# Tail of the encoder: the second half of the PLE projection moves ahead of the last gate slab, with its last row parked in SBUF

A Trainium2 kernel in raw Bass, reviewed for correctness before it was run.

## The reference

~~~python
import math
import jax, jax.numpy as jnp
from jax import lax
import numpy as np
D_MODEL = 1024
BATCH = 1
SEQ = 256
DEPTH = 1
DEC_BATCH = 1
DEC_SEQ = 1024
PAST_LEN = 128
GLA_HEADS = 4
GLA_DK = D_MODEL // 8
GLA_DV = D_MODEL // 4
GLA_QK_W = GLA_HEADS * GLA_DK
GLA_V_W = GLA_HEADS * GLA_DV
GLA_RANK = 16
GLA_TAU = 16.0
GLA_CHUNK = 64
DILATED_GROUPS = ((128, 1), (512, 4), (2048, 16))
N_GROUPS = len(DILATED_GROUPS)
ATT_HEADS = 4
ATT_HD = 128
ATT_W = N_GROUPS * ATT_HEADS * ATT_HD
ATT_OUT_W = ATT_HEADS * ATT_HD
ATT_QBLOCK = 64
NEG_INF = -1e30
D_FF = 4 * D_MODEL
PLE_DIM = 256
RMS_EPS = 1e-6
IN_SIZES = (GLA_QK_W, GLA_QK_W, GLA_V_W, GLA_V_W, GLA_RANK, GLA_RANK,
            ATT_W, ATT_W, ATT_W, D_MODEL, D_MODEL)
D_IN = sum(IN_SIZES)
kernel_name = "hybrid_gla_dilated_attn_encoder"
def _split_points():
    pts, acc = [], 0
    for s in IN_SIZES[:-1]:
        acc += s
        pts.append(acc)
    return pts
def rms_norm(x, g):
    xf = x.astype(jnp.float32)
    y = xf * lax.rsqrt(jnp.mean(xf * xf, axis=-1, keepdims=True) + RMS_EPS)
    return (y * g.astype(jnp.float32)).astype(x.dtype)
def alibi_slopes(n):
    return 2.0 ** (-8.0 * jnp.arange(1, n + 1, dtype=jnp.float32) / n)
def gla_direction(q, k, v, log_a, strict):
    B_, L, H, Dk = q.shape
    Dv = v.shape[-1]
    nc = L // GLA_CHUNK
    def chunks(t):
        return jnp.moveaxis(t.reshape(B_, nc, GLA_CHUNK, H, t.shape[-1]), 1, 0)
    b = jnp.cumsum(chunks(log_a), axis=2)
    tri = jnp.tril(jnp.ones((GLA_CHUNK, GLA_CHUNK), dtype=bool), k=-1 if strict else 0)
    def step(S, inp):
        qc, kc, vc, bc = inp
        qe = qc * jnp.exp(bc)
        ke = kc * jnp.exp(-bc)
        A = jnp.einsum('bthk,bshk->bhts', qe, ke)
        A = jnp.where(tri, A, 0.0)
        o = jnp.einsum('bhts,bshv->bthv', A, vc) + jnp.einsum('bthk,bhkv->bthv', qe, S)
        bl = bc[:, -1]
        S = jnp.exp(bl)[..., None] * S + jnp.einsum(
            'bshk,bshv->bhkv', kc * jnp.exp(bl[:, None] - bc), vc)
        return S, o
    S0 = jnp.zeros((B_, H, Dk, Dv), jnp.float32)
    _, o = lax.scan(step, S0, (chunks(q), chunks(k), chunks(v), b))
    return jnp.moveaxis(o, 0, 1).reshape(B_, L, H, Dv)
def dilated_group(q, k, v, slopes, dilation, half):
    B_, L, H, Dh = q.shape
    Ls = L // dilation
    N = B_ * dilation
    def to_sub(t):
        return t.reshape(B_, Ls, dilation, H, Dh).transpose(0, 2, 1, 3, 4).reshape(N, Ls, H, Dh)
    qs, ks, vs = to_sub(q), to_sub(k), to_sub(v)
    nb = -(-Ls // ATT_QBLOCK)
    Lp = nb * ATT_QBLOCK
    KB = ATT_QBLOCK + 2 * half
    qs = jnp.pad(qs, ((0, 0), (0, Lp - Ls), (0, 0), (0, 0)))
    kpad = ((0, 0), (half, Lp - Ls + half), (0, 0), (0, 0))
    ks = jnp.pad(ks, kpad)
    vs = jnp.pad(vs, kpad)
    qb = qs.reshape(N, nb, ATT_QBLOCK, H, Dh)
    kidx = jnp.arange(nb)[:, None] * ATT_QBLOCK + jnp.arange(KB)[None, :]
    kb = ks[:, kidx]
    vb = vs[:, kidx]
    rel = jnp.arange(ATT_QBLOCK)[:, None] - (jnp.arange(KB)[None, :] - half)
    dist = jnp.abs(rel)
    key_pos = kidx - half
    key_valid = (key_pos >= 0) & (key_pos < Ls)
    mask = (dist <= half)[None] & key_valid[:, None, :]
    s = jnp.einsum('njqhd,njkhd->njhqk', qb, kb) * (Dh ** -0.5)
    s = s - slopes[:, None, None] * (dilation * dist).astype(jnp.float32)[None]
    s = jnp.where(mask[None, :, None], s, NEG_INF)
    lse = jax.nn.logsumexp(s, axis=-1)
    p = jnp.exp(s - lse[..., None])
    o = jnp.einsum('njhqk,njkhd->njqhd', p, vb).reshape(N, Lp, H, Dh)[:, :Ls]
    lse = jnp.swapaxes(lse, 2, 3).reshape(N, Lp, H)[:, :Ls]
    o = o.reshape(B_, dilation, Ls, H, Dh).transpose(0, 2, 1, 3, 4).reshape(B_, L, H, Dh)
    lse = lse.reshape(B_, dilation, Ls, H).transpose(0, 2, 1, 3).reshape(B_, L, H)
    return o, lse
def encoder_layer(x, p, norm_mix_g, w_in, gla_wa2_f, gla_ba_f, gla_wa2_b, gla_ba_b,
                  gla_norm_g, attn_qnorm_g, attn_knorm_g, w_branch_a, w_branch_b, w_out,
                  norm_mlp_g, w_mlp1, w_mlp2, norm_ple_g, w_ple_gate, w_ple_proj):
    B_, L, _ = x.shape
    f32 = jnp.float32
    h = rms_norm(x, norm_mix_g)
    z = h @ w_in
    gq, gk, gv, gg, gaf, gab, aq, ak, av, gate_a, gate_b = jnp.split(z, _split_points(), axis=-1)
    q = gq.reshape(B_, L, GLA_HEADS, GLA_DK).astype(f32)
    k = gk.reshape(B_, L, GLA_HEADS, GLA_DK).astype(f32) * (GLA_DK ** -0.5)
    v = gv.reshape(B_, L, GLA_HEADS, GLA_DV).astype(f32)
    la_f = (jax.nn.log_sigmoid(gaf.astype(f32) @ gla_wa2_f.astype(f32) + gla_ba_f.astype(f32))
            / GLA_TAU).reshape(B_, L, GLA_HEADS, GLA_DK)
    la_b = (jax.nn.log_sigmoid(gab.astype(f32) @ gla_wa2_b.astype(f32) + gla_ba_b.astype(f32))
            / GLA_TAU).reshape(B_, L, GLA_HEADS, GLA_DK)
    o_f = gla_direction(q, k, v, la_f, False)
    o_b = jnp.flip(gla_direction(jnp.flip(q, 1), jnp.flip(k, 1), jnp.flip(v, 1),
                                 jnp.flip(la_b, 1), True), 1)
    o_a = rms_norm(o_f + o_b, gla_norm_g).reshape(B_, L, GLA_V_W)
    o_a = o_a * jax.nn.silu(gg.astype(f32))
    y_a = o_a.astype(x.dtype) @ w_branch_a
    qa = rms_norm(aq.reshape(B_, L, N_GROUPS, ATT_HEADS, ATT_HD).astype(f32),
                  attn_qnorm_g[:, None, :])
    ka = rms_norm(ak.reshape(B_, L, N_GROUPS, ATT_HEADS, ATT_HD).astype(f32),
                  attn_knorm_g[:, None, :])
    va = av.reshape(B_, L, N_GROUPS, ATT_HEADS, ATT_HD).astype(f32)
    slopes = alibi_slopes(N_GROUPS * ATT_HEADS).reshape(N_GROUPS, ATT_HEADS)
    outs, lses = [], []
    for gi, (win, dil) in enumerate(DILATED_GROUPS):
        o_g, lse_g = dilated_group(qa[:, :, gi], ka[:, :, gi], va[:, :, gi], slopes[gi],
                                   dil, win // (2 * dil))
        outs.append(o_g)
        lses.append(lse_g)
    wts = jax.nn.softmax(jnp.stack(lses, 0), axis=0)
    o_att = jnp.sum(wts[..., None] * jnp.stack(outs, 0), axis=0).reshape(B_, L, ATT_OUT_W)
    y_b = o_att.astype(x.dtype) @ w_branch_b
    merged = jax.nn.sigmoid(gate_a) * y_a + jax.nn.sigmoid(gate_b) * y_b
    x = x + merged @ w_out
    h2 = rms_norm(x, norm_mlp_g)
    x = x + jnp.square(jax.nn.relu(h2 @ w_mlp1)) @ w_mlp2
    hp = rms_norm(x, norm_ple_g)
    x = x + jax.nn.sigmoid(hp @ w_ple_gate) * (p @ w_ple_proj)
    return x
def setup_inputs(seed: int = 0) -> dict:
    key = jax.random.key(seed)
    ks = jax.random.split(key, 24)
    f32 = jnp.float32
    def nrm(k, shape, scale):
        return jax.random.normal(k, shape, f32) * scale
    def gain(k, shape):
        return 1.0 + 0.05 * jax.random.normal(k, shape, f32)
    return {
        "x_prompt": nrm(ks[0], (BATCH, SEQ, D_MODEL), 1.0),
        "x_sample": nrm(ks[1], (DEC_BATCH, DEC_SEQ, D_MODEL), 1.0),
        "p_prompt": nrm(ks[2], (DEPTH, BATCH, SEQ, PLE_DIM), 1.0),
        "p_sample": nrm(ks[3], (DEPTH, DEC_BATCH, DEC_SEQ, PLE_DIM), 1.0),
        "norm_mix_g": gain(ks[4], (D_MODEL,)),
        "w_in": nrm(ks[5], (D_MODEL, D_IN), D_MODEL ** -0.5),
        "gla_wa2_f": nrm(ks[6], (GLA_RANK, GLA_QK_W), GLA_RANK ** -0.5),
        "gla_ba_f": nrm(ks[7], (GLA_QK_W,), 0.1),
        "gla_wa2_b": nrm(ks[8], (GLA_RANK, GLA_QK_W), GLA_RANK ** -0.5),
        "gla_ba_b": nrm(ks[9], (GLA_QK_W,), 0.1),
        "gla_norm_g": gain(ks[10], (GLA_DV,)),
        "attn_qnorm_g": gain(ks[11], (N_GROUPS, ATT_HD)),
        "attn_knorm_g": gain(ks[12], (N_GROUPS, ATT_HD)),
        "w_branch_a": nrm(ks[13], (GLA_V_W, D_MODEL), GLA_V_W ** -0.5),
        "w_branch_b": nrm(ks[14], (ATT_OUT_W, D_MODEL), ATT_OUT_W ** -0.5),
        "w_out": nrm(ks[15], (D_MODEL, D_MODEL), D_MODEL ** -0.5),
        "norm_mlp_g": gain(ks[16], (D_MODEL,)),
        "w_mlp1": nrm(ks[17], (D_MODEL, D_FF), D_MODEL ** -0.5),
        "w_mlp2": nrm(ks[18], (D_FF, D_MODEL), D_FF ** -0.5),
        "norm_ple_g": gain(ks[19], (D_MODEL,)),
        "w_ple_gate": nrm(ks[20], (D_MODEL, D_MODEL), D_MODEL ** -0.5),
        "w_ple_proj": nrm(ks[21], (PLE_DIM, D_MODEL), PLE_DIM ** -0.5),
    }
def reference(x_prompt, x_sample, p_prompt, p_sample, norm_mix_g, w_in, gla_wa2_f, gla_ba_f,
              gla_wa2_b, gla_ba_b, gla_norm_g, attn_qnorm_g, attn_knorm_g, w_branch_a,
              w_branch_b, w_out, norm_mlp_g, w_mlp1, w_mlp2, norm_ple_g, w_ple_gate,
              w_ple_proj):
    y_prompt = x_prompt
    y_sample = x_sample
    for i in range(DEPTH):
        y_prompt = encoder_layer(y_prompt, p_prompt[i], norm_mix_g, w_in, gla_wa2_f, gla_ba_f,
                                 gla_wa2_b, gla_ba_b, gla_norm_g, attn_qnorm_g, attn_knorm_g,
                                 w_branch_a, w_branch_b, w_out, norm_mlp_g, w_mlp1, w_mlp2,
                                 norm_ple_g, w_ple_gate, w_ple_proj)
        y_sample = encoder_layer(y_sample, p_sample[i], norm_mix_g, w_in, gla_wa2_f, gla_ba_f,
                                 gla_wa2_b, gla_ba_b, gla_norm_g, attn_qnorm_g, attn_knorm_g,
                                 w_branch_a, w_branch_b, w_out, norm_mlp_g, w_mlp1, w_mlp2,
                                 norm_ple_g, w_ple_gate, w_ple_proj)
    return (y_prompt, y_sample)
_drawn_inputs = setup_inputs
def setup_inputs(seed=0):
    import zlib
    import numpy as np
    out = dict(_drawn_inputs(seed))
    spreads = {}
    factors = {'gla_ba_f': 5.698,
     'gla_ba_b': 5.756,
     'gla_norm_g': 3.433,
     'attn_qnorm_g': 8.0,
     'attn_knorm_g': 8.0,
     'norm_ple_g': 26.935}
    for name, (base, spread) in spreads.items():
        noise = np.random.default_rng([zlib.crc32(name.encode()), seed]).standard_normal(out[name].shape)
        drawn = base * np.exp(spread * noise) if base else spread * noise
        out[name] = __import__('jax').numpy.asarray(drawn.astype(out[name].dtype))
    for name, factor in factors.items():
        out[name] = (out[name] * factor).astype(out[name].dtype)
    return out
~~~

## The kernel before

This version passed the check below.

Parts that the change does not touch are left out, as marked.

~~~python
from contextlib import ExitStack
import concourse.bass as bass
from concourse import mybir
ALU = mybir.AluOpType
ACT = mybir.ActivationFunctionType
F32 = mybir.dt.float32
FR = mybir.dt.float32r
U8 = mybir.dt.uint8
I32 = mybir.dt.int32
P = 128
MAP_BYTES = 212832
EPS = 1e-6
MASKED = 1e32
class Chain:
    def __init__(self):
        self.n, self.base = 0, 0
    def value(self):
        self.n += 1
        return self.base + self.n + 1
    def enter(self, i, per):
        self.before, self.per, self.n = self.n, per, 0
        self.base = self.base + self.before + i * per
# ... lines 23 to 25 left out
def encoder(nc, a, out_p, out_s):
    D = a["x_sample"].shape[2]
    TS, TP = a["x_sample"].shape[1], a["x_prompt"].shape[1]
    T = TS + TP
    KT = D // P
    NT = T // P
    H = 4
    DK, DV = 128, 256
    RANK = a["gla_wa2_f"].shape[0]
    CHUNKS = [(0, 512), (512, 512), (1024, 256)]
    FF = a["w_mlp1"].shape[1]
    PLE = a["p_sample"].shape[3]
    BLK = NT
    C_GQ = 0
    C_GK = C_GQ + H * DK
    C_GV = C_GK + H * DK
    C_GG = C_GV + H * DV
    C_LR = C_GG + H * DV
    C_AQ = C_LR + 2 * RANK
    C_AK = C_AQ + 3 * H * P
    C_AV = C_AK + 3 * H * P
    C_GATE = C_AV + 3 * H * P
    SLOTS = 18
    N_HEAD = 1
    N_REST = N_HEAD + H * SLOTS
    REST = 2 * KT - 3 * H
    N_C1 = N_REST + REST
    N_C2 = N_C1 + 2 * KT
    N_D = N_C2 + KT
    N_P0, N_G, N_P1 = N_D, N_D + 1, N_D + 1 + KT
    def w_slot(n):
        return (n + (n >= N_D)) % 2
    def slab_chunks(n):
        return 3 * n
    with ExitStack() as ctx:
        first = {}
        def sem(name, start=1):
            s = ctx.enter_context(nc.semaphore(name))
            first[s] = start
            return s
        base = (nc.sbuf_base + 31) // 32 * 32
        ctx.enter_context(nc.sbuf_tensor("whole_map", [P, MAP_BYTES // 4], F32))
        ROW = T * 4
        O_HLO = KT * ROW
        O_WHI = 2 * KT * ROW
        O_WLO = O_WHI + 8192
        O_RAW = O_WLO + 8192
        O_WORK = O_RAW + 4096
        O_SMALL = O_WORK + 18 * ROW
        def at(name, shape, dt, off):
            return nc.alloc_sbuf_tensor_at(name, shape, dt, offset=base + off)
        act_hi = at("act_hi", [P, KT, T], FR, 0)
        act_lo = at("act_lo", [P, KT, T], FR, O_HLO)
        w_hi = at("w_hi", [P, 2, 1024], FR, O_WHI)
# ... lines 80 to 106 left out
        KEPT = ([half_row(16, 0), half_row(16, 1), half_row(17, 0), half_row(17, 1)],
                [half_row(0, 1), half_row(2, 1), half_row(1, 0), half_row(3, 0)])
        T_ROWS = {5: half_row(4, 1), 6: half_row(6, 1), 4: half_row(5, 0)}
        T_ROWS_LAST = {5: KEPT[0][0], 6: KEPT[0][1], 4: KEPT[0][3]}
# ... lines 111 to 168 left out
        banks = ctx.enter_context(nc.psum_tensor("banks", [P, 8, 512], F32))
        bank = [banks[:, i, :] for i in range(8)]
        def dram(name, shape):
            return nc.dram_tensor(name, shape, F32, kind="Internal").ap()
# ... lines 173 to 250 left out
        STORED = {1: 16, 2: 16, 3: 64, 4: 16 * KT, 5: 64 * H, 6: 64 * H, 7: 48 * H}
        op_loaded, op_high, op_low = [stat_stored, cw_stored, gate_stored, oa_stored], sem("op_high"), sem("op_low")
        OP_LOADED = (16 + 128 * H, 16 + 16 * H, 16 + 48 * H, 16 + 32 * H)
        even_loaded, odd1_loaded, odd0_loaded = (
            x_loaded[0:2], x_loaded[2:4], x_loaded[4:6])
        LOADED = 16
# ... lines 257 to 269 left out
        Y_STORED = 16
# ... lines 271 to 350 left out
        Y_ROW, B_ROW = (10, 2), (11, 7)
# ... lines 352 to 354 left out
        T_BLOCK, BSTEP = 11, 4
        T_WA2 = 100
        T_STAT = T_BLOCK + BSTEP * BLK
        T_LR, T_Y, T_ABS, T_EXP, T_LN = (268, 275), (272, 280), (274, 282), (277, 285), 286
        T_SCAN, T_DECAY, T_QK, T_KEND = (292, 313), (314, 328), (328, 335), 341
        T_CW, T_COMBINE = 269, 283
        T_VT, T_VN = (322, 325, 330, 334, 337), (327, 328, 334, 340, 341)
        T_GLA, GSTEP = 352, 6
        T_OUT = T_GLA + GSTEP * NT
        def gate_row(j):
            if j >= 4:
                return work[:, 4 + j, :]
            return x_next[:] if j % 2 else work[:, 12, :]
        def staging(j):
            return work[:, 12 if j >= 4 and j % 2 else 13, :]
        def y_bank(j, c):
            return (3, 4, 5)[c] if j == KT - 1 else 5 + c
        PAIRS = FF // (2 * P)
        PRODUCTS = 7 * PAIRS
# ... lines 374 to 410 left out
        X_SUMS = [(4, 0), (4, 1), (4, 2), (3, 0), (3, 1), (3, 2), (4, 3), (3, 3)] + [
            (m, a) for m in (1, 7, 6) for a in range(4)]
        X_REST = [(3, 3)] + [(m, a) for m in (5, 1, 7, 6) for a in range(4)]
        X_HIGHS = [(m, a) for a in range(3) for m in (2, 4)] + [(2, 3), (3, 0), (3, 1), (3, 2), (4, 3)] + X_REST
        X_LOWS = [(m, a) for a in range(3) for m in (2, 4)] + [(3, 0), (3, 1), (3, 2), (2, 3), (4, 3)] + X_REST
        NAMES = ("s4", "s2", "s3", "c21")
# ... lines 417 to 425 left out
        GROUPS = PAIRS // 4
        SECOND = 28 * GROUPS
# ... lines 428 to 434 left out
        OP_SLOT = [o % 4 for o in range(7 * GROUPS - 3)] + [2, 3, 0]
# ... lines 436 to 468 left out
        SQ_ROWS = (4, 5, 6, 7, 0, 1, 2, 3)
        X_TILES = [(t0 // P, (t0 + tw) // P) for t0, tw in CHUNKS]
        REST_ROWS = (work[:, 16, :], work[:, 17, :], work[:, 16, :], x_next[:])
        Z_OF = [0, 1, 2, 3, 4, 5, 0, 1, 2, 3, 4, 5, 0, 1, 2, 3, 4, 5]
# ... lines 473 to 475 left out
        def _(sp):
            def load(n, src, width=1024, first=False):
                if not first:
                    sp.wait_ge(w_split, n + 1)
# ... lines 480 to 506 left out
            for i in range(PAIRS):
                for m in (1, 0):
                    if i:
                        sp.wait_ge(sw_sum, sums_of(7 * i - 1) + 1)
                    elif m:
                        sp.wait_ge(w_split, N_D + 1)
                    else:
                        sp.wait_ge(mm_done, slab_chunks(N_D) + 1)
                    sp.sem_inc(sp_passed, 1)
                    sp.dma_start((w_raw if m else raw_1)[:].rearrange("p (k n) -> p k n", n=P),
# ... lines 517 to 521 left out
            for pp in range(2):
                load_w2(0, 0, 2 * pp, even_loaded[pp])
                load_w2(0, 0, 4 + 2 * pp, even_loaded[pp])
            sp.wait_ge(sp_done, PRODUCTS - 1)
            for pp in range(2):
                load_w2(0, 1, 4 + 2 * pp, odd1_loaded[pp])
            sp.wait_ge(v_done, 3)
            for pp in range(2):
                load_w2(0, 1, 2 * pp, odd0_loaded[pp])
            sp.wait_ge(sw_sum, sums_of(PRODUCTS - 1) + 1)
            load(N_P0, w_pp[:, :, 0:512])
            for kg in range(1, GROUPS):
                for pp in range(2):
                    sp.wait_ge(vw_low, second_at(kg - 1, 1, 2 * pp + 1) + 2)
                    load_w2(kg, 0, 2 * pp, even_loaded[pp])
                    load_w2(kg, 0, 4 + 2 * pp, even_loaded[pp])
                    load_w2(kg, 1, 4 + 2 * pp, odd1_loaded[pp])
                for pp in range(2):
                    sp.wait_ge(vw_low, second_at(kg - 1, 2, 2 * pp + 1) + 2)
                    load_w2(kg, 1, 2 * pp, odd0_loaded[pp])
            for j in range(KT):
                load(N_G + j, w_pg[:, :, j * P:j * P + P])
            load(N_P1, w_pp[:, :, 512:1024])
            last = staging(KT - 1).rearrange("p (n d) -> p n d", d=P)
            for c, (t0, tw) in enumerate(CHUNKS):
                if c == 0:
                    sp.wait_ge(last_read, 1)
                else:
                    sp.wait_ge(yt_read, 3 * (KT - 1) + c + 1)
                sp.sem_inc(sp_passed, 1)
                dst, d0 = (y_s, t0) if t0 < TS else (y_p, t0 - TS)
                sp.dma_start(dst[d0:d0 + tw, :].rearrange("(n p) d -> p n d", p=P)[:, :, (KT - 1) * P:KT * P],
                             last[:, t0 // P:(t0 + tw) // P, :]).then_inc(last_stored[c], 16)
            for c in range(3):
                sp.wait_ge(last_stored[c], 32)
        @block.gpsimd
        def _(pool):
            own = Chain()
            nc.gpsimd.memset(ident[:], 0.0).then_inc(ident_ready, 1)
            pool.wait_ge(ident_ready, 1)
            nc.gpsimd.affine_select(out=ident[:], in_=ident[:], compare_op=ALU.not_equal, fill=1.0, base=0,
                                    pattern=[[-1, P]], channel_multiplier=1).then_inc(ident_ready, 1)
            nc.gpsimd.memset(eps[:], EPS)
            nc.gpsimd.memset(wa2_raw[:], 0.0).then_inc(wa2_zero, 1)
# ... lines 566 to 641 left out
            def store_gate(n, zrow, rows, stored):
                pool.wait_ge(evac, slab_chunks(n + 1) + 1)
                pool.sem_inc(pool_passed, 1)
                pool.dma_start(gate_d[rows, :], zrow).then_inc(stored, 16)
# ... lines 646 to 743 left out
            def load_x(j, e):
# ... lines 745 to 748 left out
                else:
                    pool.wait_ge(mm_done, slab_chunks(N_C2 - 1 + e) + 6 * j + 1)
                    pool.sem_inc(pool_passed, 1)
                dst = x_row(e).rearrange("p (n d) -> p n d", d=P)
# ... lines 753 to 761 left out
            for t in range(KT):
                if t < KT - 2:
                    j, e = divmod(t + 2, 2)
                    pool.wait_ge(mm_done, slab_chunks(N_C2 + t + 1) + 1)
                    pool.sem_inc(pool_passed, 1)
                    dst = x_row(e).rearrange("p (n d) -> p n d", d=P)
# ... lines 768 to 770 left out
                if t < KT - 1:
                    pool.wait_ge(evac, slab_chunks(N_C2 + t + 1) + 1)
                    pool.sem_inc(pool_passed, 1)
                    pool.dma_start(x1_d[t * P:t * P + P, :], work[:, t, :]).then_inc(x1_stored[t % 2], 16)
# ... lines 775 to 862 left out
        def _(pe):
# ... lines 864 to 923 left out
            def unit_steps(h, g, tau):
# ... lines 925 to 936 left out
                if tau in (9, 10, 14):
                    i = (9, 10, 14).index(tau)
                    if i == 0:
                        pe.wait_ge(evac, slab_chunks(N_HEAD + 3 * g + 3) + h * (3 * SLOTS) + 1)
                        pe.wait_ge(prt_read, 10 * u + 1)
                    elif i == 1:
# ... lines 943 to 984 left out
            def gla_steps(h, tick):
                if tick in T_LR:
                    d = T_LR.index(tick)
                    if d == 0:
                        pe.wait_ge(wa2_split, 2 * h + 3)
                        pe.wait_ge(stt_read, 2 * h + 3)
                        pe.wait_ge(evac, 4)
                    else:
                        pe.wait_ge(y_read, 2 * h + 2)
# ... lines 994 to 997 left out
                if tick in T_VT:
                    i = T_VT.index(tick)
                    pe.wait_ge(evac, slab_chunks(N_HEAD + 12) + i // 2 + 2 + h * (3 * SLOTS))
                    if i == 0:
                        pe.wait_ge(o_read, 30 * h + 31)
# ... lines 1003 to 1062 left out
            for h in range(H):
                for tick in range(24 * SLOTS):
                    t, c, k = tick // 24, tick % 24 // 8, tick % 8
                    if k == 0:
                        if c == 0:
                            pe.wait_ge(w_split, N_HEAD + t + 1 + h * SLOTS + 1)
                        pe.wait_ge(evac, slab_chunks(N_HEAD + t - 1) + c + 1 + h * (3 * SLOTS) + 1)
                    mm = steps((N_HEAD + t) % 2, c, k, k + 1, KT, act_hi, act_lo)
                    if k == 7:
# ... lines 1072 to 1115 left out
            def s_product(g):
# ... lines 1117 to 1121 left out
                if g < 2:
                    pe.wait_ge(evac, slab_chunks(N_D - 1) + g + 3)
                elif g >= 4:
                    j, r, _ = product(g - 4)
# ... lines 1126 to 1199 left out
            P_TURN = second_at(GROUPS - 1, 5, 0)
# ... lines 1201 to 1214 left out
            def transposed_y(j, c):
                t0, tw = CHUNKS[c]
                pe.wait_ge(y_ready, 3 * j + c + 2)
                for q in range(tw // P):
                    mm = nc.tensor.transpose(bank[y_bank(j, c)][:, q * P:q * P + P],
                                             gate_row(j)[:, t0 + q * P:t0 + q * P + P], ident[:])
                mm.then_inc(yt_done, 1)
            def projected(half):
                n = N_P1 if half else N_P0
                pe.wait_ge(p_low, 6)
                for jt in range(4):
                    for c, (t0, tw) in enumerate(CHUNKS):
                        if jt == 0:
                            ready(n, c)
                            if not half:
                                pe.wait_ge(v_evac, SECOND - 4 + c // 2 + 2)
                        elif half:
                            pe.wait_ge(pp_mul, 3 * (3 + jt) + c + 2)
                        else:
                            pe.wait_ge(pp_read, 3 * (jt - 1) + c + 2)
                        mm = steps(w_slot(n), c, 0, 2, 2, p_hi, p_lo, column=lambda k: 4 * k + jt)
                        mm.then_inc(mm_done if jt == 3 else pp_done, 1)
                    if half and jt:
                        pe.wait_ge(yt_read, 3 * (jt + 3) + 1)
                        for c in range(3):
                            transposed_y(jt + 3, c)
            projected(0)
            for j in range(KT):
                n = N_G + j
                for c in range(3):
                    ready(n, c)
                    pe.wait_ge(n_low, 17 if c else 13)
                    steps(w_slot(n), c, 0, KT, KT, act_hi, act_lo).then_inc(mm_done, 1)
                    if j == 0 and c == 0:
                        pe.wait_ge(acc_ple, KT)
                        pe.wait_ge(v_evac, SECOND + 1)
                        column_sums(x_next[:]).then_inc(x1_ss, 1)
                    if 1 <= j <= 4 and c == 1:
                        pe.wait_ge(n_ln, 4)
                        pe.wait_ge(yt_read, 3 * j - 2)
                        for y in range(3):
                            transposed_y(j - 1, y)
            projected(1)
            for c in range(3):
                if c == 2:
                    pe.wait_ge(yt_read, 3 * (KT - 2) + 2)
                transposed_y(KT - 1, c)
        @block.scalar
        def _(act):
            A = nc.scalar.activation
            own = Chain()
            def split_high(n, slot, width=1024):
                act.wait_ge(w_loaded, 16 * n + 32)
                act.wait_ge(mm_done, slab_chunks(n - 1) + 1)
                A(w_hi[:, slot, 0:width], w_raw[:, 0:width], ACT.Copy).then_inc(w_high, 1)
            def chunk_done(n, c):
                act.wait_ge(mm_done, slab_chunks(n) + c + 2)
            lr = w_raw[:].rearrange("p (k n) -> p k n", n=P)
            act.dma_start(lr[:, :, 32:64], w_in[:, :, C_LR:C_LR + 2 * RANK]).then_inc(w_loaded, 32)
            act.dma_start(g_mix[:], a["norm_mix_g"].rearrange("(k p) -> p k", p=P)).then_inc(g_mix_loaded, 16)
            done = []
            def squares(t, before):
                act.wait_ge(x_loaded[t], 16)
                if before:
                    act.wait_ge(x_sumsq, before)
# ... lines 1280 to 1293 left out
            act.wait_ge(w_loaded, 32)
            A(w_hi[:, 0, :], w_raw[:], ACT.Copy).then_inc(w_high, 1)
            squares(8, 6)
            x_highs(0, 4, KT)
            x_highs(1, 0, KT)
            act.wait_ge(w_loaded, 48)
            A(w_hi[:, 1, :], w_raw[:], ACT.Copy).then_inc(w_high, 1)
            x_highs(2, 0, KT)
            act.wait_ge(const_dma, 80)
            for c, (t0, tw) in enumerate(CHUNKS):
                act.wait_ge(mm_done, c + 2)
                if c == 0:
                    act.wait_ge(x_sumsq, 7)
                A(ar[0:32, 2, t0:t0 + tw], bank[c][32:64, 0:tw], ACT.Copy).then_inc(lr_high, 1)
                act.wait_ge(x_norm, NT + c + 1)
                for r0 in (0, 64):
                    A(lowrank[r0:r0 + 32, t0:t0 + tw], ar[0:32, 3, t0:t0 + tw], ACT.Copy).then_inc(lr_high, 1)
            act.wait_ge(evac, 4)
            act.wait_ge(const_pool, 2)
            act.wait_ge(const_dve, 2)
            def unit_steps(h, g, tau):
                u = 3 * h + g
                kz, qz = (z[:, 3 * (g % 2) + i, :] for i in range(2))
                if tau in (-40, -23):
                    e = int(tau == -23)
                    act.wait_ge(evac, slab_chunks(N_HEAD + 3 * g + 1 + e) + h * (3 * SLOTS) + 1)
                    if g == 0 and e == 0:
                        act.wait_ge(head_done, h + 1)
# ... lines 1322 to 1324 left out
                if tau in (-31, -15):
                    e = int(tau == -15)
                    act.wait_ge(sq_folded, 4 * u + 2 * e + 3)
                    A(sq_parts[64 * e:64 * e + 32, 0, :], ar[0:32, 11, :], ACT.Copy).then_inc(sq_ready, 1)
                if tau == -7:
                    act.wait_ge(ss_done, u + 2)
# ... lines 1331 to 1341 left out
                if at_ == 0 and 0 <= b < BLK:
# ... lines 1343 to 1345 left out
                    w_ = P * len(pieces(g, b))
                    A(prt[:, b % 2, 0:w_], bank[5][:, 0:w_], ACT.Copy).then_inc(prt_read, 1)
            def gla_steps(h, tick):
                if tick == T_WA2:
                    act.wait_ge(head_loaded, 64 * (h + 1))
                    act.wait_ge(lr_done, 2 * h + 1)
                    for d, raw in enumerate((wa2_raw[32:64, :], wa2_raw[64:96, :])):
                        A(wa2[32:64, d, :], raw, ACT.Copy)
                        A(wa2[64:96, d, :], raw, ACT.Copy).then_inc(wa2_high, 1)
                if tick == T_CW + 1:
                    act.wait_ge(cexp_in, h + 2)
# ... lines 1357 to 1408 left out
                if 0 <= j < 5 and at_ == 0:
# ... lines 1410 to 1412 left out
                    for d, tile in ((0, j), (1, NT - 1 - j)):
                        act.wait_ge(o_done, 20 * h + 2 * j + d + 2)
                        A(o_gla[:, :, tile * P:tile * P + P], bank[6 + d][:, 0:DV].rearrange("p (v t) -> p v t", v=2),
                          ACT.Copy).then_inc(go_copied, 1)
            start = own.base + own.n
            with act.Fori(0, H) as h:
                own.enter(h, 5)
                for tick in range(24 * SLOTS + 1):
                    t, r = divmod(tick, 24)
                    if tick % 8 == 0 and tick:
# ... lines 1423 to 1449 left out
                        for dst, src in parts:
                            ins = A(dst, src, ACT.Copy, scale=DK ** -0.5 if tt == 9 else 1.0)
                        ins.then_inc(evac, 1)
                    if tick == 24 * SLOTS:
                        break
# ... lines 1455 to 1460 left out
            for j in range(REST):
# ... lines 1462 to 1464 left out
                for c, (t0, tw) in enumerate(CHUNKS):
                    chunk_done(N_REST + j, c)
                    if j == 2 and c == 0:
                        act.wait_ge(row_stored[j - 2], 16)
                    A(REST_ROWS[j][:, t0:t0 + tw], bank[c][:, 0:tw], ACT.Copy).then_inc(evac, 1)
                    if j == REST - 1:
                        if c == 0:
                            act.wait_ge(oa_loaded, 16 * KT)
                        for k in range(KT):
                            A(act_hi[:, k, t0:t0 + tw], merged[:, k, t0:t0 + tw], ACT.Copy).then_inc(c_high, 1)
                if j == REST - 2:
                    act.wait_ge(ob_loaded, 64)
                    for k in range(4):
                        A(ob_hi[:, k, :], work[:, 4 + k, :], ACT.Copy).then_inc(c_high, 1)
            def merged_high(c, k):
                t0, tw = CHUNKS[c]
                act.wait_ge(m_done, 3 * k + c + 2)
                A(act_hi[:, k, t0:t0 + tw], merged[:, k, t0:t0 + tw], ACT.Copy).then_inc(m_high, 1)
            def gates_sigmoid(j):
                for e in range(2):
# ... lines 1485 to 1509 left out
            def piece_high(m, a):
# ... lines 1511 to 1515 left out
                else:
                    act.wait_ge(xs_sum, X_SUMS.index((m, a)) + 2)
                    src = x_sum_at(m, a)
                A(x_operand(m, a)[0], src, ACT.Copy).then_inc(xs_high, 1)
            def weight_high(g):
                i, q, m = product(g)
                parts = weight_parts(m)
                w = ring[(g + 1) % 3]
                if len(parts) == 1:
                    act.wait_ge(raw_loaded[parts[0][0]], 16 * i + 16)
                    if g >= 3:
                        act.wait_ge(sp_done, g - 1)
                    A(w[:, 0, :].rearrange("p (a n) -> p a n", n=P), raw_part(*parts[0]), ACT.Copy).then_inc(sw_high, 1)
                else:
                    act.wait_ge(sw_sum, sums_of(g) + 1)
                    A(w[:, 0, :], ring_f[(g + 1) % 3][:], ACT.Copy).then_inc(sw_high, 1)
            def scaled(k, c0, c1):
                dst = x_next[:] if k == KT - 1 else work[:, k, :]
                A(dst[:, c0:c1], work[:, k, c0:c1], ACT.Copy, scale=g_mlp[:, k:k + 1]).then_inc(h_ready, 1)
            def out_tile(t):
                n = N_C2 + t
                split_high(n + 1, (n + 1) % 2)
                for c, (t0, tw) in enumerate(CHUNKS):
                    act.wait_ge(xt_done, 3 * t + c + 2)
                    A(work[:, t, t0:t0 + tw], bank[3 + c][:, 0:tw], ACT.Copy).then_inc(xt_read, 1)
                act.wait_ge(evac, slab_chunks(n + 1) + 1)
                act.wait_ge(x1_acc, t + 2)
                A(work[:, 16, :], work[:, t, :], ACT.Square).then_inc(x1_sq, 1)
# ... lines 1544 to 1550 left out
            for t in range(KT - 1):
                out_tile(t)
            act.wait_ge(mm_done, slab_chunks(N_D - 1) + 1)
            weight_high(0)
            act.wait_ge(x1_stored[KT % 2], 16 * (KT // 2))
# ... lines 1556 to 1560 left out
            for c, (t0, tw) in enumerate(CHUNKS):
                act.wait_ge(mm_done, slab_chunks(N_D - 1) + c + 2)
                A(work[:, KT - 1, t0:t0 + tw], bank[c][:, 0:tw], ACT.Copy).then_inc(evac, 1)
                act.wait_ge(evac, slab_chunks(N_D - 1) + c + 2)
                A(work[:, 16, t0:t0 + tw], work[:, KT - 1, t0:t0 + tw], ACT.Square).then_inc(x1_sq, 1)
                scaled(KT - 1, t0, t0 + tw)
# ... lines 1567 to 1590 left out
            def v_weight_high(h):
# ... lines 1592 to 1601 left out
                else:
# ... lines 1603 to 1606 left out
                    else:
                        src = ring_f[ring_of(h)][:].rearrange("p (a n) -> p a n", n=P)
                A(w[:, 0, :].rearrange("p (a n) -> p a n", n=P), src, ACT.Copy).then_inc(vw_high, 1)
            def op_high_made(o, q):
                act.wait_ge(op_loaded[OP_SLOT[o]], OP_LOADED[OP_SLOT[o]] + 16 * op_turn(o))
                A(op_high_part(o, q), op_raw_part(o, q), ACT.Copy).then_inc(op_high, 1)
            left = 0
            for g in range(PRODUCTS + 1):
# ... lines 1615 to 1641 left out
            def p_high_part(i):
                act.wait_ge(p_tr, i + 2)
                A(p_hi[:].rearrange("p a t -> p (a t)")[:, 512 * i:512 * i + 512], bank[i][:], ACT.Copy).then_inc(p_high, 1)
            def square(q):
                k = SQ_ROWS[q]
# ... lines 1647 to 1650 left out
                if q >= 3:
                    act.wait_ge(acc_ple, q - 1)
                A(x_next[:] if q == 0 else work[:, 12 + (q - 1) % 2, :], xres[:, k, :], ACT.Square).then_inc(sq_ple, 1)
            def norm_high(k, side):
                part = slice(640 * side, 640 * side + 640)
                A(act_hi[:, k, part], xres[:, k, part], ACT.Copy, scale=g_ple[:, k:k + 1]).then_inc(n_high, 1)
            TAIL = SECOND - 28
            for h in range(SECOND):
# ... lines 1659 to 1681 left out
                if h >= SECOND - 2:
                    for k in range(4 * (h - (SECOND - 2)), 4 * (h - (SECOND - 2)) + 4):
                        if k == 0:
                            act.wait_ge(vw_low, SECOND + 1)
                        norm_high(k, 0)
            def y_out(j, c):
                t0, tw = CHUNKS[c]
                if c == (1 if j == KT - 1 else 0):
                    before = j - 2 if j >= 5 else j - 1
                    if before >= 0:
                        act.wait_ge(y_stored[before % 2], Y_STORED + 32 * (before // 2 + 1))
                act.wait_ge(yt_done, 3 * j + c + 2)
                A(staging(j)[:, t0:t0 + tw], bank[y_bank(j, c)][:, 0:tw], ACT.Copy).then_inc(yt_read, 1)
            def last_high(p):
                act.wait_ge(v_evac, second_at(GROUPS - 1, 3, p) + 2)
                act.wait_ge(u2_added, 8 + p + 2)
                norm_high(p, 1)
            def projection_out(jt, c):
                t0, tw = CHUNKS[c]
                if jt < 3:
                    act.wait_ge(pp_done, 3 * jt + c + 2)
                else:
                    chunk_done(N_P0, c)
                A(work[:, 8 + jt, t0:t0 + tw], bank[c][:, 0:tw], ACT.Copy).then_inc(pp_read if jt < 3 else evac, 1)
            last_high(0)
            last_high(1)
            projection_out(0, 0)
            last_high(2)
            projection_out(0, 1)
            projection_out(0, 2)
            last_high(3)
            square(4)
            projection_out(1, 0)
            projection_out(1, 1)
            square(5)
            projection_out(1, 2)
            act.wait_ge(v_done, SECOND + 1)
            split_high(N_G, w_slot(N_G))
            projection_out(2, 0)
            square(6)
            projection_out(2, 1)
            projection_out(2, 2)
            square(7)
            for c in range(3):
                projection_out(3, c)
            for j in range(KT):
                n = N_G + j
                split_high(n + 1, w_slot(n + 1))
                if j == 0:
                    act.wait_ge(x1_ss, 5)
                    act.wait_ge(n_r, 2)
                    for c, (t0, tw) in enumerate(CHUNKS):
                        A(r_bc[:, t0:t0 + tw], bank[3 + c][:, 0:tw], ACT.Ln, bias=eps[:], scale=1.0 / D).then_inc(n_ln, 1)
                    act.wait_ge(n_ln, 4)
                    A(r_bc[:], r_bc[:], ACT.Exp, scale=-0.5).then_inc(n_r, 1)
                for c, (t0, tw) in enumerate(CHUNKS):
                    if 1 <= j <= 4 and c == 2:
                        for y in range(3):
                            y_out(j - 1, y)
                    row = gate_row(j)[:, t0:t0 + tw]
                    act.wait_ge(evac, slab_chunks(n) + c + 2)
                    A(row, row, ACT.Sigmoid).then_inc(pg_sig, 1)
            for j in range(4, KT):
                for c in range(1 if j == KT - 1 else 0, 3):
                    y_out(j, c)
        @block.vector
        def _(dve):
            v_ = nc.vector
            own = Chain()
            def split_low(n, slot, width=1024):
                dve.wait_ge(w_high, n + 2)
                v_.tensor_tensor(w_lo[:, slot, 0:width], w_raw[:, 0:width], w_hi[:, slot, 0:width].bitcast(F32),
                                 ALU.subtract).then_inc(w_split, 1)
            def chunk_done(n, c):
                dve.wait_ge(mm_done, slab_chunks(n) + c + 2)
            lr = w_raw[:].rearrange("p (k n) -> p k n", n=P)
            v_.memset(lr[:, :, 0:32], 0.0).then_inc(w_zero, 1)
            v_.memset(lr[:, :, 64:P], 0.0).then_inc(w_zero, 1)
            def squares(t, before):
                dve.wait_ge(x_loaded[t], 16)
                if before:
                    dve.wait_ge(x_sumsq_d, before)
                v_.tensor_tensor_reduce(out=x_sq2[:], in0=x_in[:, t, :], in1=x_in[:, t, :], scale=1.0, scalar=0.0,
                                        op0=ALU.mult, op1=ALU.add, accum_out=ssx[:, t:t + 1]).then_inc(x_sumsq_d, 1)
            def normed_x(g):
                dve.wait_ge(x_r, g + 1)
# ... lines 1768 to 1802 left out
            for c, (t0, tw) in enumerate(CHUNKS):
# ... lines 1804 to 1809 left out
                v_.tensor_tensor(lowrank[32:64, t0:t0 + tw], ar[0:32, 3, t0:t0 + tw], lowrank[0:32, t0:t0 + tw].bitcast(F32),
                                 ALU.subtract).then_inc(evac, 1)
            dve.wait_ge(const_pool, 2)
            def unit_steps(h, g, tau):
# ... lines 1814 to 2058 left out
            M_HIGH = ([(0, k) for k in range(KT - 1)] + [(1, k) for k in range(KT - 1)] + [(0, KT - 1)]
# ... lines 2060 to 2137 left out
            def squares_added(t):
# ... lines 2139 to 2141 left out
                for c, (t0, tw) in enumerate(CHUNKS):
                    dve.wait_ge(xt_read, 3 * t + c + 2)
                    dve.wait_ge(mm_done, slab_chunks(n) + c + 2)
                    v_.tensor_tensor(row[:, t0:t0 + tw], bank[c][:, 0:tw], row[:, t0:t0 + tw], ALU.add).then_inc(evac, 1)
                dve.wait_ge(x1_acc, t + 2)
                dve.wait_ge(x1_sq, t + 2)
# ... lines 2148 to 2165 left out
            dve.wait_ge(h_ready, KT)
            dve.wait_ge(mm_done, slab_chunks(N_D - 1) + 2)
            for pair in range(3):
                piece_sum(3, pair)
# ... lines 2170 to 2320 left out
            for g in range(PRODUCTS + 1):
                if g + 2 < PRODUCTS:
                    weight_sum(g + 2)
                if g == 0:
                    piece_low(3, 3)
                    weight_low(2)
                    dve.wait_ge(mm_done, slab_chunks(N_D) + 1)
                if g:
                    added(g - 1)
# ... lines 2330 to 2358 left out
            def square_added(q):
                dve.wait_ge(acc_ple, q)
                dve.wait_ge(sq_ple, q + 2)
                v_.tensor_tensor(x_next[:], x_next[:], work[:, 12 + (q - 1) % 2, :], ALU.add).then_inc(acc_ple, 1)
            TAIL = SECOND - 28
            for h in range(SECOND + 1):
# ... lines 2365 to 2380 left out
                    dve.wait_ge(v_done, 4 * (7 * GROUPS - 1) + 1)
                    norm_low(k, 1, k - 4)
                if h == SECOND - 2:
                    dve.wait_ge(v_done, SECOND - 1)
                    split_low(N_P0, w_slot(N_P0))
                if 25 <= h - TAIL < 28:
                    square_added(h - TAIL - 24)
                if h == SECOND - 1:
                    for k in range(4):
                        norm_low(k, 0, 4 + k)
            for k in range(4, KT):
                norm_low(k, 0, 4 + k)
            for k in range(4):
                norm_low(k, 1, 12 + k)
            square_added(4)
            square_added(5)
            split_low(N_G, w_slot(N_G))
            square_added(6)
            square_added(7)
            split_low(N_G + 1, w_slot(N_G + 1))
            dve.wait_ge(n_r, 3)
            def gated(j):
                for c, (t0, tw) in enumerate(CHUNKS):
                    row = gate_row(j)[:, t0:t0 + tw]
                    dve.wait_ge(pg_sig, 3 * j + c + 2)
                    if j < 4:
                        dve.wait_ge(pp_read, 10)
                        dve.wait_ge(evac, slab_chunks(N_G) + 1)
                        proj = work[:, 8 + j, t0:t0 + tw]
                    else:
                        if j < KT - 1:
                            dve.wait_ge(pp_done, 9 + 3 * (j - 4) + c + 2)
                        else:
                            chunk_done(N_P1, c)
                        proj = bank[c][:, 0:tw]
                    v_.tensor_tensor(row, proj, row, ALU.mult).then_inc(pp_mul, 1)
                    dve.wait_ge(pp_mul, 3 * j + c + 2)
                    v_.tensor_tensor(row, xres[:, j, t0:t0 + tw], row, ALU.add).then_inc(y_ready, 1)
            for j in range(KT):
                n = N_G + j
                if j:
                    split_low(n + 1, w_slot(n + 1))
                for c, (t0, tw) in enumerate(CHUNKS):
                    chunk_done(n, c)
                    if 2 <= j < 4 and c == 0:
                        dve.wait_ge(yt_done, 3 * (j - 1) + 1)
                    v_.tensor_tensor(gate_row(j)[:, t0:t0 + tw], bank[c][:, 0:tw], r_bc[:, t0:t0 + tw], ALU.mult
                                     ).then_inc(evac, 1)
                if j < 4:
                    gated(j)
            for j in range(4, KT):
                gated(j)
            dve.wait_ge(y_stored[(KT - 3) % 2], Y_STORED + 32 * ((KT - 3) // 2 + 1))
            dve.wait_ge(yt_done, 3 * (KT - 1) + 2)
            v_.tensor_copy(staging(KT - 1)[:, 0:512], bank[y_bank(KT - 1, 0)][:]).then_inc(last_read, 1)
_INS = ["x_prompt", "x_sample", "p_prompt", "p_sample", "norm_mix_g", "w_in", "gla_wa2_f", "gla_ba_f", "gla_wa2_b",
        "gla_ba_b", "gla_norm_g", "attn_qnorm_g", "attn_knorm_g", "w_branch_a", "w_branch_b", "w_out", "norm_mlp_g",
        "w_mlp1", "w_mlp2", "norm_ple_g", "w_ple_gate", "w_ple_proj"]
def kernel(**inputs):
    import numpy as _np
    import concourse.bacc as _bacc
    from concourse import mybir as _mybir
    from concourse.bass_utils import run_bass_kernel_spmd as _run
    nc = _bacc.Bacc("TRN2", target_bir_lowering=False, num_devices=1)
    arrays, aps = {}, {}
    for name in _INS:
        x = _np.ascontiguousarray(inputs[name])
        arrays[f"in_{name}_dram"] = x
        aps[name] = nc.dram_tensor(f"in_{name}_dram", x.shape, _mybir.dt.from_np(x.dtype), kind="ExternalInput").ap()
    outs = []
    for name in ("x_prompt", "x_sample"):
        outs.append(nc.dram_tensor(f"out_{name}_dram", inputs[name].shape, _mybir.dt.float32, kind="ExternalOutput").ap())
    encoder(nc, aps, *outs)
    r = _run(nc, [arrays], core_ids=[0])
    return r.results[0]["out_x_prompt_dram"], r.results[0]["out_x_sample_dram"]
~~~

## The change

The change shortens the end of the kernel. The second projection slab `N_P1` is loaded, split and multiplied before the last gate slab, so projections and outputs for rows 4 to 6 finish while the last gate is still being prepared. The scalar engine copies the projection of row 7 to `x_next`, which frees banks 0 to 2 for the last gate slab. Row 7 is then gated, transposed and stored chunk by chunk as its gate matmuls finish.

~~~diff
--- before.py
+++ after.py
@@ -51,11 +51,13 @@
     REST = 2 * KT - 3 * H
     N_C1 = N_REST + REST
     N_C2 = N_C1 + 2 * KT
     N_D = N_C2 + KT
-    N_P0, N_G, N_P1 = N_D, N_D + 1, N_D + 1 + KT
+    N_P0, N_G, N_P1 = N_D, N_D + 1, N_D + KT
     def w_slot(n):
         return (n + (n >= N_D)) % 2
+    def gate_slab(j):
+        return N_G + j + (j == KT - 1)
     def slab_chunks(n):
         return 3 * n
     with ExitStack() as ctx:
         first = {}
@@ -539,10 +541,11 @@
                 for pp in range(2):
                     sp.wait_ge(vw_low, second_at(kg - 1, 2, 2 * pp + 1) + 2)
                     load_w2(kg, 1, 2 * pp, odd0_loaded[pp])
             for j in range(KT):
-                load(N_G + j, w_pg[:, :, j * P:j * P + P])
-            load(N_P1, w_pp[:, :, 512:1024])
+                if j == KT - 1:
+                    load(N_P1, w_pp[:, :, 512:1024])
+                load(gate_slab(j), w_pg[:, :, j * P:j * P + P])
             last = staging(KT - 1).rearrange("p (n d) -> p n d", d=P)
             for c, (t0, tw) in enumerate(CHUNKS):
                 if c == 0:
                     sp.wait_ge(last_read, 1)
@@ -1239,9 +1242,11 @@
                         for c in range(3):
                             transposed_y(jt + 3, c)
             projected(0)
             for j in range(KT):
-                n = N_G + j
+                n = gate_slab(j)
+                if j == KT - 1:
+                    projected(1)
                 for c in range(3):
                     ready(n, c)
                     pe.wait_ge(n_low, 17 if c else 13)
                     steps(w_slot(n), c, 0, KT, KT, act_hi, act_lo).then_inc(mm_done, 1)
@@ -1253,10 +1258,11 @@
                         pe.wait_ge(n_ln, 4)
                         pe.wait_ge(yt_read, 3 * j - 2)
                         for y in range(3):
                             transposed_y(j - 1, y)
-            projected(1)
-            for c in range(3):
+                    if j == KT - 1 and c == 1:
+                        transposed_y(KT - 1, 0)
+            for c in range(1, 3):
                 if c == 2:
                     pe.wait_ge(yt_read, 3 * (KT - 2) + 2)
                 transposed_y(KT - 1, c)
         @block.scalar
@@ -1700,10 +1706,11 @@
                 t0, tw = CHUNKS[c]
                 if jt < 3:
                     act.wait_ge(pp_done, 3 * jt + c + 2)
                 else:
-                    chunk_done(N_P0, c)
-                A(work[:, 8 + jt, t0:t0 + tw], bank[c][:, 0:tw], ACT.Copy).then_inc(pp_read if jt < 3 else evac, 1)
+                    chunk_done(N_P0 if jt == 3 else N_P1, c)
+                row = work[:, 8 + jt, t0:t0 + tw] if jt < 4 else x_next[:, t0:t0 + tw]
+                A(row, bank[c][:, 0:tw], ACT.Copy).then_inc(pp_read if jt < 3 else evac, 1)
             last_high(0)
             last_high(1)
             projection_out(0, 0)
             last_high(2)
@@ -1724,10 +1731,20 @@
             square(7)
             for c in range(3):
                 projection_out(3, c)
             for j in range(KT):
-                n = N_G + j
-                split_high(n + 1, w_slot(n + 1))
+                n = gate_slab(j)
+                if j == KT - 1:
+                    split_high(n, w_slot(n))
+                    for y in range(4, KT - 2):
+                        for c in range(3):
+                            y_out(y, c)
+                    for c in range(3):
+                        projection_out(KT - 1, c)
+                    for c in range(3):
+                        y_out(KT - 2, c)
+                else:
+                    split_high(n + 1, w_slot(n + 1))
                 if j == 0:
                     act.wait_ge(x1_ss, 5)
                     act.wait_ge(n_r, 2)
                     for c, (t0, tw) in enumerate(CHUNKS):
@@ -1740,11 +1757,10 @@
                             y_out(j - 1, y)
                     row = gate_row(j)[:, t0:t0 + tw]
                     act.wait_ge(evac, slab_chunks(n) + c + 2)
                     A(row, row, ACT.Sigmoid).then_inc(pg_sig, 1)
-            for j in range(4, KT):
-                for c in range(1 if j == KT - 1 else 0, 3):
-                    y_out(j, c)
+            for c in range(1, 3):
+                y_out(KT - 1, c)
         @block.vector
         def _(dve):
             v_ = nc.vector
             own = Chain()
@@ -2398,42 +2414,50 @@
             square_added(6)
             square_added(7)
             split_low(N_G + 1, w_slot(N_G + 1))
             dve.wait_ge(n_r, 3)
-            def gated(j):
-                for c, (t0, tw) in enumerate(CHUNKS):
+            def gated(j, chunks=range(3)):
+                for c in chunks:
+                    t0, tw = CHUNKS[c]
                     row = gate_row(j)[:, t0:t0 + tw]
                     dve.wait_ge(pg_sig, 3 * j + c + 2)
                     if j < 4:
                         dve.wait_ge(pp_read, 10)
                         dve.wait_ge(evac, slab_chunks(N_G) + 1)
                         proj = work[:, 8 + j, t0:t0 + tw]
+                    elif j < KT - 1:
+                        dve.wait_ge(pp_done, 9 + 3 * (j - 4) + c + 2)
+                        proj = bank[c][:, 0:tw]
                     else:
-                        if j < KT - 1:
-                            dve.wait_ge(pp_done, 9 + 3 * (j - 4) + c + 2)
-                        else:
-                            chunk_done(N_P1, c)
-                        proj = bank[c][:, 0:tw]
+                        dve.wait_ge(evac, slab_chunks(N_P1) + c + 2)
+                        proj = x_next[:, t0:t0 + tw]
                     v_.tensor_tensor(row, proj, row, ALU.mult).then_inc(pp_mul, 1)
                     dve.wait_ge(pp_mul, 3 * j + c + 2)
                     v_.tensor_tensor(row, xres[:, j, t0:t0 + tw], row, ALU.add).then_inc(y_ready, 1)
+            def last_row_out():
+                dve.wait_ge(y_stored[(KT - 3) % 2], Y_STORED + 32 * ((KT - 3) // 2 + 1))
+                dve.wait_ge(yt_done, 3 * (KT - 1) + 2)
+                v_.tensor_copy(staging(KT - 1)[:, 0:512], bank[y_bank(KT - 1, 0)][:]).then_inc(last_read, 1)
             for j in range(KT):
-                n = N_G + j
-                if j:
+                n = gate_slab(j)
+                if j == KT - 1:
+                    split_low(n, w_slot(n))
+                    for y in range(4, KT - 1):
+                        gated(y)
+                elif j:
                     split_low(n + 1, w_slot(n + 1))
                 for c, (t0, tw) in enumerate(CHUNKS):
                     chunk_done(n, c)
                     if 2 <= j < 4 and c == 0:
                         dve.wait_ge(yt_done, 3 * (j - 1) + 1)
                     v_.tensor_tensor(gate_row(j)[:, t0:t0 + tw], bank[c][:, 0:tw], r_bc[:, t0:t0 + tw], ALU.mult
                                      ).then_inc(evac, 1)
+                    if j == KT - 1:
+                        gated(j, (c,))
+                        if c == 1:
+                            last_row_out()
                 if j < 4:
                     gated(j)
-            for j in range(4, KT):
-                gated(j)
-            dve.wait_ge(y_stored[(KT - 3) % 2], Y_STORED + 32 * ((KT - 3) // 2 + 1))
-            dve.wait_ge(yt_done, 3 * (KT - 1) + 2)
-            v_.tensor_copy(staging(KT - 1)[:, 0:512], bank[y_bank(KT - 1, 0)][:]).then_inc(last_read, 1)
 _INS = ["x_prompt", "x_sample", "p_prompt", "p_sample", "norm_mix_g", "w_in", "gla_wa2_f", "gla_ba_f", "gla_wa2_b",
         "gla_ba_b", "gla_norm_g", "attn_qnorm_g", "attn_knorm_g", "w_branch_a", "w_branch_b", "w_out", "norm_mlp_g",
         "w_mlp1", "w_mlp2", "norm_ple_g", "w_ple_gate", "w_ple_proj"]
 def kernel(**inputs):
~~~

## The check

The check is the build for the chip, then a run in the instruction-level simulator with its race detector on. The run must end, and the outputs must be finite and agree with the reference within bounds. The ways it can end:

A. it passes
B. a data race: two accesses to the same memory (SBUF, PSUM or DRAM) that nothing orders, a PSUM bank conflict among them
C. a semaphore race: a wait that different increments can meet, or an increment or clear that is not ordered with a wait and can change what the wait sees
D. deadlock or hang: instructions wait on each other for ever, whether the build finds the cycle, the simulator stops, or the run times out
E. NaN or inf turns up in an output or on the way
F. wrong values: finite, but they differ from the reference by more than the check allows
G. a read of memory that was never written or still holds another tile's data, or an access out of bounds
H. the build refuses the kernel: no space, an operand or instruction that the hardware rules do not allow, or a check of the builder such as low-precision accumulation
I. the chip stops the program with an error

## The review, before the run

**Slab numbering.** With KT = 8, gates 0 to 6 sit at N_D+1 to N_D+7, `N_P1` at N_D+8, and gate 7 at N_D+9. SP loads in that order. ACT calls `split_high(n + 1, ...)` up to j = 6, which reaches `N_P1`, then `split_high(n, ...)` for gate 7. DVE matches with `split_low`. Each slab is split once. `w_slot` alternates, and the `mm_done` wait in `split_high` covers the slab two back. Safe.

**Counts.** `pp_done` gives 9 increments per half, and `9 + 3 * (j - 4) + c + 2` names the right one for rows 4 to 6. `pp_mul`, `pg_sig` and `y_ready` each keep one producer and the order 3j + c. `yt_read` still gets 23 increments, with chunk (7,0) taken by DVE. Safe.

**Deadlock.**
- PE in `projected(1)` needs `gated(4..6)`. DVE runs these after gate 7's `split_low`, which needs only gate 6's matmuls and the load.
- `transposed_y(5)` and `transposed_y(6)` need `y_out(4)` and `y_out(5)`, which ACT runs before `projection_out(KT - 1, c)`.
- `transposed_y(KT - 1, 0)` after c == 1 needs only `gated(7, (0,))`. `last_row_out` then waits for that transpose and for row 5's store.
- No cycle found.

**Buffer `x_next`.** It last held gate row 3. ACT waited for that row's transposes through `yt_done` in `y_out(3, c)`, so the new write is ordered after all its users.

**Other PSUM banks and staging.** Banks 5 to 7 are guarded by `yt_read`. Banks 3 and 4 were released by `n_ln`. Row 12 is guarded by `y_stored`. Safe.

**Semaphore `evac`.** This is the place that deserves the least trust. Gate slabs are counted by DVE, while `N_P1` is now counted by ACT. Let E = 3·N_P1. After gate 6, `evac` stands at E+1. ACT passed all three gate 6 waits before reaching `projection_out`, so the hand-over from DVE to ACT is ordered.

The hand-over back is the doubt. ACT should raise `evac` to E+2, E+3 and E+4 for chunks 0, 1 and 2, and DVE should then raise it to E+5 for gate 7 chunk 0. The body of `ready` is not shown. The head loop's equivalent waits for chunk c of the previous slab only, which here is E+c+2.

PE may therefore start gate 7 chunk 0 at E+2, with ACT's copies of chunks 1 and 2 still pending. DVE's `chunk_done(n, 0)` needs only that matmul, and then it executes `.then_inc(evac, 1)`.

Before that increment DVE waits for gate 7's `w_high`, for `pg_sig` and `pp_done` of rows 4 to 6, and for `mm_done`. None comes after ACT's copies of chunks 1 and 2. PE's wait `yt_read` ≥ 19 reaches only `y_out(5, 2)`, which precedes them in ACT's stream.

So E+3 can be reached by ACT's chunk 1 or by DVE's gate 7 chunk 0. PE's `ready(n, 1)` takes E+3 as leave to overwrite bank 1, which ACT may still be reading. DVE's `dve.wait_ge(evac, slab_chunks(N_P1) + c + 2)` at c = 1 has the same weakness: two of DVE's own increments already cover it, so it does not prove that `x_next` chunk 1 is written.

Actual timing hides this, since three ACT copies are far shorter than 24 or so matmuls. A detector that works from ordering does not rely on timing.

The existing hand-overs that are visible are all closed. There is `act.wait_ge(evac, 4)` before the head. There is `act.wait_ge(evac, slab_chunks(n + 1) + 1)` in `out_tile`. There is `dve.wait_ge(n_r, 3)` between `N_P0` and gate 0. The new hand-over has no such line.

**Numerics.** The same products are formed; one operand passes through an fp32 SBUF copy. Shapes match, since `x_next` is a full row.

Chances: A 0.20, B 0.10, C 0.62, D 0.04, E 0.01, F 0.01, G 0.01, H 0.01, I 0.00

Forecast: C

## The result

The version failed with a semaphore race.

~~~text
SemaphoreRace: DVE (I-24190) increments semaphore 117:evac from 331 to 332 and is not ordered after PE (I-17416)'s wait for it >= 330, which can be met by Activation (I-20169) (incremented it to 330) and also by this update: on hardware the wait may pass after either.
~~~

## The repair

A later version passed the same check. Against the failing version:

~~~diff
--- before.py
+++ after.py
@@ -2437,18 +2437,19 @@
                 dve.wait_ge(y_stored[(KT - 3) % 2], Y_STORED + 32 * ((KT - 3) // 2 + 1))
                 dve.wait_ge(yt_done, 3 * (KT - 1) + 2)
                 v_.tensor_copy(staging(KT - 1)[:, 0:512], bank[y_bank(KT - 1, 0)][:]).then_inc(last_read, 1)
             for j in range(KT):
                 n = gate_slab(j)
                 if j == KT - 1:
                     split_low(n, w_slot(n))
                     for y in range(4, KT - 1):
                         gated(y)
+                    dve.wait_ge(evac, slab_chunks(N_P1) + 4)
                 elif j:
                     split_low(n + 1, w_slot(n + 1))
                 for c, (t0, tw) in enumerate(CHUNKS):
                     chunk_done(n, c)
                     if 2 <= j < 4 and c == 0:
                         dve.wait_ge(yt_done, 3 * (j - 1) + 1)
                     v_.tensor_tensor(gate_row(j)[:, t0:t0 + tw], bank[c][:, 0:tw], r_bc[:, t0:t0 + tw], ALU.mult
                                      ).then_inc(evac, 1)
                     if j == KT - 1:
~~~

## Why

**Numbers.** With D_MODEL = 1024, KT = 8. The slab constants give N_REST = 73, N_C1 = 77, N_C2 = 93 and N_D = 101. After the change N_P1 = N_D + KT = 109, so `slab_chunks(N_P1)` = 327, and the last gate slab is 110. `evac` counts three chunks per slab from a start of 1, so after gate 6 (slab 108) it stands at 328.

**The fault.** The change gives slab 109's three increments to ACT: `projection_out(KT - 1, c)` copies banks 0 to 2 to `x_next` and increments `evac`. These should take it to 329, 330 and 331. Slab 110's increments come from DVE, in the multiply by `r_bc`, and should take it to 332, 333 and 334. No line makes DVE's first increment wait for ACT's second and third.

PE's `ready(n, c)` is left out above. The tool's wait for 330 fits c = 1 of slab 110, which needs ACT's chunk 1 copy out of bank 1. PE can start chunk 0 of gate 7 at 329, after ACT's first copy alone. When those matmuls finish, DVE's `chunk_done(n, 0)` passes and its multiply increments `evac`.

DVE's earlier waits concern `split_low`, rows 4 to 6 and `mm_done`. None of them comes after ACT's copies of chunks 1 and 2. So the step from 329 to 330 can be ACT's chunk 1 or DVE's gate 7 chunk 0.

**The message.** In the run ACT made 330, and DVE later made 331 to 332. The DVE update must be gate 7's chunk 0. DVE's chunk 1 increment follows `chunk_done(n, 1)`, hence PE's chunk 1 matmuls, hence the very wait that is named. Of DVE's gate 7 increments, only chunk 0's is not ordered after that wait. On hardware it could come before ACT's second increment and meet the wait in its place.

The same gap weakens `dve.wait_ge(evac, slab_chunks(N_P1) + c + 2)` in `gated`. At c = 1 it asks for 330, which ACT's first increment and DVE's own increments already reach. By itself it therefore does not prove that chunk 1 of `x_next` is written. The read is covered all the same: `gated` first waits for `pg_sig`, which ACT raises for row 7 after its three copies and behind its own wait for `evac` at 332, and DVE adds just one gate 7 increment before that. The tool stopped before reporting anything on this.

**The repair.** Its only added line is `dve.wait_ge(evac, slab_chunks(N_P1) + 4)`, placed before DVE's gate 7 chunks. That is 331. DVE has left the count at 328 and has no increment outstanding, so only ACT's three copies can reach it.

DVE's first increment is then always the step to 332, and PE's waits for 329, 330 and 331 can be met by ACT alone. When DVE passes, banks 0 to 2 have been read and all of `x_next` is written, which also makes the `evac` waits in `gated` sound on their own.

This is a cure and not a silencing, because it supplies the missing order between the two engines. It adds no cycle: ACT's three copies come before anything that needs gate 7's results. The repaired version passed the check.

**Not settled.** The simulator's report does not show what values result if DVE goes first. A separate semaphore for ACT's copies would also separate the two producers; not run.

## On a chip

It could do harm if ACT lagged behind PE's chunk 0 matmuls and DVE's multiply: PE could write bank 1 while ACT still reads it, which the Trainium skill's page "PSUM — Partial Sum Buffer" describes as a collision error with wrong data for the reader, or before ACT reads it, so that `x_next` would receive gate 7's matmul results in place of the projection. In the reported run ACT had made the count 330 itself, so the usual timing may hide it; how often a chip would lose this race is not shown.

## The review in hindsight

The forecast was right. The deciding step was to count `evac` across the hand-over of producer, from DVE to ACT at `N_P1` and back to DVE at gate 7, and then to list everything DVE waits for before its first gate 7 increment. That gave "So E+3 can be reached by ACT's chunk 1 or by DVE's gate 7 chunk 0". E+3 is 330, the value in the message, and the two producers named are the tool's two.

It also inferred the hidden `ready` from the head loop's printed wait, and the number bears that out. It compared the new hand-over with the earlier ones, such as `dve.wait_ge(n_r, 3)`, and found no such line here.

One remark went further than the printed code: "Actual timing hides this, since three ACT copies are far shorter than 24 or so matmuls" rests on a matmul count inside `steps`, which is left out. The remark on the `evac` wait in `gated` is right about that wait alone; it leaves out the `pg_sig` wait before it, which covers the read of `x_next`. The forecast depended on neither.

## What to carry to other kernels

When a change puts some increments of a counting semaphore on another engine, check both ends of that stretch: whether the new producer starts after the old one has finished, and whether the old one resumes after the new one's last increment. A wait by a third engine on the first chunk alone does not order the later chunks. Ask of each threshold which increments could make up the count, including the waiter's own.
